# A change to a kernel

A Trainium2 kernel in Tile for eight cores. Each change is traced through the code before it is run; then its result is given, and at the end why.

## The inputs

From the reference program:

~~~python
D_MODEL = 1024
BATCH = 1
SEQ = 512
DEPTH = 1
D_MIX = D_MODEL
C_CONV = D_MIX // 4
C_POOL = D_MIX // 4
C_ATTN = D_MIX - C_CONV - C_POOL
DIFF_HEADS = 4
DIFF_HEAD_DIM = C_ATTN // (2 * DIFF_HEADS)
CONV_WIDTH = 31
POOL_WINDOWS = (2, 4, 8, 16)
POOL_GROUP = C_POOL // len(POOL_WINDOWS)
N_IN = 2 * C_CONV + C_POOL + 3 * C_ATTN
N_EXPERT_GROUPS = 4
EXPERTS_PER_GROUP = 4
N_EXPERTS = N_EXPERT_GROUPS * EXPERTS_PER_GROUP
D_EXPERT = D_MODEL // 4
MOE_TOP_K = 2
ATTN_BLOCK = 128
NORM_EPS = 1e-6
kernel_name = "hymba_conv_pool_diffattn_hmoe"
_drawn_inputs = setup_float32
def setup_float32(seed: int = 0) -> dict:
    key = jax.random.key(0)
    ks = iter(jax.random.split(key, 40))
    L = DEPTH
    def nrm(shape, scale):
        return jax.random.normal(next(ks), shape, jnp.float32) * scale
    def gain(shape):
        return 1.0 + nrm(shape, 0.02)
    return {
        "x": nrm((BATCH, SEQ, D_MODEL), 1.0),
        "attn_norm_g": gain((L, D_MODEL)),
        "w_in": nrm((L, D_MODEL, N_IN), D_MODEL ** -0.5),
        "conv_w": nrm((L, CONV_WIDTH, C_CONV), CONV_WIDTH ** -0.5),
        "conv_b": nrm((L, C_CONV), 0.02),
        "conv_ln_g": gain((L, C_CONV)),
        "conv_ln_b": nrm((L, C_CONV), 0.02),
        "conv_pw_w": nrm((L, C_CONV, C_CONV), C_CONV ** -0.5),
        "conv_pw_b": nrm((L, C_CONV), 0.02),
        "pool_w": nrm((L, len(POOL_WINDOWS), POOL_GROUP, POOL_GROUP), POOL_GROUP ** -0.5),
        "pool_scale": gain((L, C_POOL)),
        "q_norm_g": gain((L, DIFF_HEAD_DIM)),
        "k_norm_g": gain((L, DIFF_HEAD_DIM)),
        "lambda_q1": nrm((L, DIFF_HEAD_DIM), 0.1),
        "lambda_k1": nrm((L, DIFF_HEAD_DIM), 0.1),
        "lambda_q2": nrm((L, DIFF_HEAD_DIM), 0.1),
        "lambda_k2": nrm((L, DIFF_HEAD_DIM), 0.1),
        "attn_sub_norm_g": gain((L, 2 * DIFF_HEAD_DIM)),
        "w_out": nrm((L, D_MIX, D_MODEL), D_MIX ** -0.5),
        "ffn_norm_g": gain((L, D_MODEL)),
        "router_g_w": nrm((L, D_MODEL, N_EXPERT_GROUPS), D_MODEL ** -0.5),
        "router_g_b": nrm((L, N_EXPERT_GROUPS), 0.01),
        "router_e_w": nrm((L, D_MODEL, N_EXPERTS), D_MODEL ** -0.5),
        "router_e_b": nrm((L, N_EXPERTS), 0.01),
        "w_gate": nrm((L, N_EXPERTS, D_MODEL, D_EXPERT), D_MODEL ** -0.5),
        "w_up": nrm((L, N_EXPERTS, D_MODEL, D_EXPERT), D_MODEL ** -0.5),
        "w_down": nrm((L, N_EXPERTS, D_EXPERT, D_MODEL), D_EXPERT ** -0.5),
    }
def setup_float32(seed=0):
    import zlib
    import numpy as np
    out = dict(_drawn_inputs(seed))
    spreads = {}
    factors = {'conv_b': 4.198,
     'conv_ln_g': 26.146,
     'conv_ln_b': 25.375,
     'conv_pw_b': 18.929,
     'pool_scale': 21.121,
     'q_norm_g': 5.093,
     'k_norm_g': 4.612,
     'lambda_k1': 2.715,
     'attn_sub_norm_g': 17.171,
     'router_g_b': 64.0,
     'router_e_b': 54.403,
     'ffn_norm_g': 7.729}
    for name, (base, spread) in spreads.items():
        noise = np.random.default_rng([zlib.crc32(name.encode()), seed]).standard_normal(out[name].shape)
        drawn = base * np.exp(spread * noise) if base else spread * noise
        out[name] = __import__('jax').numpy.asarray(drawn.astype(out[name].dtype))
    for name, factor in factors.items():
        out[name] = (out[name] * factor).astype(out[name].dtype)
    return out
def setup_inputs():
    return {k: jnp.asarray(v).astype(jnp.bfloat16) for k, v in setup_float32(0).items()}
~~~

## The kernel

This version passes the check below. Parts that the changes do not touch are left out, as marked.

~~~python
import numpy as np
import ml_dtypes
import concourse.bass as bass
from concourse import mybir
BF = mybir.dt.bfloat16
F32 = mybir.dt.float32
FR = mybir.dt.float32r
AF = mybir.ActivationFunctionType
ALU = mybir.AluOpType
AX = mybir.AxisListType
ET = mybir.EngineType
EPS = 1e-6
NEG = -1.0e30
MESH = ("core_a", "core_b", "hbm")
def input_shard_spec():
    return {
        "w_gate": (None, MESH, None, None),
        "w_up": (None, MESH, None, None),
        "w_down": (None, MESH, None, None),
    }
def _core_constants():
    c = np.zeros((8, 128, 132), np.float32)
# ... lines 23 to 41 left out
def _sum_selectors():
    s = np.zeros((128, 4, 64), np.float32)
    for R in range(8):
        for i in range(16):
            for j in range(4):
                s[R * 16 + i, j, 16 * j + i] = 1.0
    return s.astype(ml_dtypes.bfloat16)
CHUNKS = ((0, 256), (256, 256), (512, 256), (768, 128), (896, 128))
def kernel(tc, ins, outs):
# ... lines 51 to 56 left out
    GROUPS = [list(range(8))]
# ... lines 58 to 61 left out
    ):
        def psum(tag, bufs, dtype=F32, shape=None):
            return pp.tile(shape or [128, 512], dtype, name=tag, tag=tag, bufs=bufs)
        def split(name, shape, src, eng=None):
            hi = sb.tile(shape, BF, name=name + "_h")
            lo = sb.tile(shape, BF, name=name + "_l")
            nc.scalar.copy(hi[:], src)
            (eng or nc.vector).tensor_tensor(lo[:], src, hi[:], ALU.subtract)
            return hi, lo
        early = tc.sbuf_pool(name="ea", bufs=1)
        ea = early.__enter__()
        x_sb = [ea.tile([128, 1024], BF, name=f"x{i}") for i in range(4)]
        wqkv = ea.tile([128, 8, 256], BF, name="wqkv")
        wcp = sb.tile([128, 8, 768], BF, name="wcp")
        x_own = sb.tile([128, 1024], BF, name="x_own")
        ident = sb.tile([128, 128], BF, name="ident")
        identf = sb.tile([128, 128], F32, name="identf")
        cst = sb.tile([128, 132], F32, name="cst")
        va = sb.tile([128, 128], BF, name="va")
        vb = sb.tile([128, 128], BF, name="vb")
        vec = sb.tile([128, 128], BF, name="vec")
        sgate = sb.tile([16, 256], BF, name="sgate")
        sel = sb.tile([128, 4, 64], BF, name="sel")
        w_out = sb.tile([128, 8, 1024], BF, name="w_out")
        w_pw = sb.tile([128, 2, 256], BF, name="w_pw")
        w_pool = sb.tile([128, 2, 128], BF, name="w_pool")
        wr = sb.tile([128, 8, 20], BF, name="wr")
        wrf = ea.tile([128, 8, 20], F32, name="wrf")
        wrh = sb.tile([128, 8, 20], BF, name="wrh")
        wrl = sb.tile([128, 8, 20], BF, name="wrl")
        rb = sb.tile([64, 20], BF, name="rb")
        wg = [sb.tile([128, 8, 256], BF, name=f"wg{e}") for e in range(2)]
        wu = [sb.tile([128, 8, 256], BF, name=f"wu{e}") for e in range(2)]
        e1_out = sb.tile([128, 8, 64], F32, name="e1_out")
        hfa = [sb.tile([128, 8, 4, 64], BF, name=f"hfa{i}") for i in range(2)]
        nla = sb.tile([128, 8, 64], F32, name="nla")
        gat = sb.tile([16, 8, 64], BF, name="gat")
        rs = [sb.tile([128, 4, w], BF, name=f"rs{c}") for c, (_, w) in enumerate(CHUNKS)]
        fin = [sb.tile([64, 8, 256], BF, name=f"fin{c}") for c in range(4)]
# ... lines 101 to 103 left out
        warm = sb.tile([128, 512], BF, name="warm")
# ... lines 105 to 109 left out
        nc.vector.memset(w_pool[:], 0.0)
        nc.gpsimd.memset(ident[:], 0.0)
        nc.gpsimd.affine_select(out=ident[:], in_=ident[:], pattern=[[-1, 128]], compare_op=ALU.not_equal, fill=1.0, base=0, channel_multiplier=1)
        nc.sync.dma_start(out=va[0:8, :], in_=ins["attn_norm_g"][0].rearrange("(k p) -> k p", p=128))
        nc.sync.dma_start(out=x_sb[0][:], in_=x[0, 0:128, :])
        apid = nc.scalar.partition_id()
        nc.scalar.dma_start(out=wqkv[:, :, 0:64], in_=wv[:, :, bass.ds(apid * 64 + 768, 64)])
        nc.scalar.dma_start(out=wqkv[:, :, 64:128], in_=wv[:, :, bass.ds(apid * 64 + 1280, 64)])
        nc.scalar.preload_act_table_set("natural_log_exp_and_others")
        for i in range(1, 4):
            nc.sync.dma_start(out=x_sb[i][:], in_=x[0, 128 * i:128 * i + 128, :])
        pid = nc.sync.partition_id()
        nc.sync.dma_start(out=wqkv[:, :, 128:256], in_=wv[:, :, bass.ds((pid // 2) * 128 + 1792, 128)])
        nc.sync.dma_start(out=vb[8:9, 0:64], in_=ins["q_norm_g"][0:1, :])
        nc.sync.dma_start(out=vb[8:9, 64:128], in_=ins["k_norm_g"][0:1, :])
        for n, nm in enumerate(("lambda_q1", "lambda_k1", "lambda_q2", "lambda_k2")):
            nc.sync.dma_start(out=vb[9 + n:10 + n, 0:64], in_=ins[nm][0:1, :])
        nc.sync.dma_start(out=cst[:], in_=cst_d[bass.ds(pid, 1), :, :].rearrange("o p k -> (o p) k"))
        nc.sync.dma_start(out=vec[16:78, :], in_=ins["conv_w"][0].rearrange("j (h p) -> (j h) p", p=128))
        def vec2(at, nm):
            nc.sync.dma_start(out=vec[at:at + 2, :], in_=ins[nm][0].rearrange("(k p) -> k p", p=128))
        def out_half(half):
            nc.sync.dma_start(out=w_out[:, 4 * half:4 * half + 4, :], in_=ins["w_out"][0, 512 * half:512 * half + 512, :].rearrange("(k p) n -> p k n", p=128))
        def pool_group(g):
            o = (g % 2) * 64
            nc.sync.dma_start(out=w_pool[o:o + 64, g // 2, o:o + 64], in_=ins["pool_w"][0, g, :, :])
        vec2(86, "pool_scale")
        nc.sync.dma_start(out=vec[88:89, :], in_=ins["attn_sub_norm_g"][0:1, :])
        nc.sync.dma_start(out=wcp[:], in_=wv[:, :, 0:768])
        nc.sync.dma_start(out=vec[8:16, :], in_=ins["ffn_norm_g"][0].rearrange("(k p) -> k p", p=128))
        vec2(78, "conv_b")
        vec2(80, "conv_ln_g")
        vec2(82, "conv_ln_b")
        vec2(84, "conv_pw_b")
        out_half(1)
        nc.sync.dma_start(out=x_own[0:64, :], in_=x[0, bass.ds(pid * 64, 64), :])
        pool_group(0)
        pool_group(1)
        out_half(0)
        pool_group(2)
        pool_group(3)
        nc.sync.dma_start(out=w_pw[:], in_=ins["conv_pw_w"][0].rearrange("(k p) n -> p k n", p=128))
        nc.sync.dma_start(out=wr[:, :, 0:4], in_=ins["router_g_w"][0].rearrange("(k p) n -> p k n", p=128))
        nc.sync.dma_start(out=wr[:, :, 4:20], in_=ins["router_e_w"][0].rearrange("(k p) n -> p k n", p=128))
        nc.sync.dma_start(out=rb[:, 0:4], in_=ins["router_g_b"][0, :].partition_broadcast(64))
        nc.sync.dma_start(out=rb[:, 4:20], in_=ins["router_e_b"][0, :].partition_broadcast(64))
        nc.sync.dma_start(out=sgate[:], in_=sg_d[bass.ds(pid, 1), :, :].rearrange("o p k -> (o p) k"))
        nc.sync.dma_start(out=sel[:], in_=sel_d[:, :, :])
        def late_loads():
            for t in wg + wu:
                nc.vector.memset(t[:, 0, 0:1], 0.0)
            for e in range(2):
                nc.sync.dma_start(out=wg[e][:], in_=ins["w_gate"][0, e].rearrange("(k p) n -> p k n", p=128))
                nc.sync.dma_start(out=wu[e][:], in_=ins["w_up"][0, e].rearrange("(k p) n -> p k n", p=128))
        tabs = ea.tile([128, 512], F32, name="tabs")
        epst = sb.tile([128, 1], F32, name="epst")
        ones_bf = sb.tile([128, 128], BF, name="ones_bf")
        ones_f = sb.tile([128, 128], F32, name="ones_f")
        eps64 = sb.tile([128, 2, 128], BF, name="eps64")
        epsf = sb.tile([128, 128], F32, name="epsf")
        blkr = sb.tile([128, 128], FR, name="blkr")
        ones_r = sb.tile([128, 128], FR, name="ones_r")
        identc = sb.tile([128, 128], F32, name="identc")
        blk = sb.tile([128, 128], F32, name="blk")
        shift = sb.tile([128, 128], BF, name="shift")
        xT = sb.tile([128, 8, 544], BF, name="xT")
        gA = sb.tile([128, 8], F32, name="gA")
        gB = sb.tile([128, 16], F32, name="gB")
        vecT = sb.tile([128, 128], F32, name="vecT")
        wh = ea.tile([128, 8, 256], BF, name="wh")
        wl = ea.tile([128, 8, 256], BF, name="wl")
        wf = ea.tile([128, 8, 128], F32, name="wf")
        st = sb.tile([128, 5, 4], F32, name="st")
        d1 = ea.tile([128, 544], FR, name="d1")
        dg = ea.tile([128, 512], BF, name="dg")
        eps2 = sb.tile([128, 1], F32, name="eps2")
        v_sb = ea.tile([128, 4, 128], FR, name="v_sb")
        qh = ea.tile([128, 512], BF, name="qh")
        ql = ea.tile([128, 512], BF, name="ql")
        kh = ea.tile([128, 2, 2, 256], BF, name="kh")
        o_sb = sb.tile([128, 512], F32, name="o_sb")
        hw = ea.tile([128, 8, 96], F32, name="hw")
        rown = sb.tile([128, 96], F32, name="rown")
        cw = sb.tile([128, 62], BF, name="cw")
        diag = [sb.tile([128, 31, 128], BF, name=f"diag{h}") for h in range(2)]
        p0 = ea.tile([128, 2, 96], F32, name="p0")
        sA = ea.tile([128, 2, 96], F32, name="sA")
        sB = ea.tile([128, 2, 96], F32, name="sB")
        sC = ea.tile([128, 2, 96], F32, name="sC")
        sD = ea.tile([128, 2, 96], F32, name="sD")
        dsum = sb.tile([128, 2, 64], F32, name="dsum")
        hTo = [sb.tile([128, 8, 96], BF, name=f"hTo{q}") for q in range(2)]
        cen = sb.tile([128, 256], FR, name="cen")
        cenf = sb.tile([128, 256], F32, name="cenf")
        yb = sb.tile([128, 2, 64], FR, name="yb")
        xc, ec, mixP = (sb.tile([128, 2, 64], F32, name=n) for n in ("xc", "ec", "mixP"))
        xq = sb.tile([128, 2, 64], BF, name="xq")
        rl = sb.tile([128, 64], F32, name="rl")
        oa = sb.tile([128, 4, 64], F32, name="oa")
        oq = sb.tile([128, 4, 64], BF, name="oq")
        ol = sb.tile([128, 256], F32, name="ol")
        mixA = sb.tile([128, 4, 64], F32, name="mixA")
        mixA2 = [sb.tile([128, 4, 64], BF, name=f"mixA{q}") for q in range(2)]
        mixP2 = [sb.tile([128, 2, 64], BF, name=f"mixP{q}") for q in range(2)]
        mixC2 = [sb.tile([128, 2, 64], BF, name=f"mixC{q}") for q in range(2)]
        sc = sb.tile([128, 2, 64], FR, name="sc")
        w_pwr = sb.tile([128, 2, 256], FR, name="w_pwr")
        dpl = [sb.tile([128, 2, 64], BF, name=f"dpl{q}") for q in range(2)]
        gpid = nc.gpsimd.partition_id()
        tpid = nc.tensor.partition_id()
        with tc.collective(
            replica_groups=GROUPS,
            shared_outs=[e1_out[:], hfa[0][:], hfa[1][:], gat[:], nla[:]] + [r[:] for r in rs] + [f[:] for f in fin],
            sems=5 + 2 * len(CHUNKS),
        ) as cc:
            sm = cc.sems
            def send(at, dst, src, **pat):
                inc = cc.remote_dma_broadcast_einops(dst, src, remote_sem=sm[at], **pat)
                cc.wait_inc(sm[at], inc, acquire=[dst])
            qk = [None, None]
            zv = psum("acc", 1)
            oT = None
            def cols(t, n, w):
                return t.rearrange("p (k o) -> p k o", o=1).to_broadcast([128, n, w])
            trs = {}
            def xpose(i):
                trs[i] = psum("tr", 2, BF, [128, 8, 128])
                for k in range(8):
                    nc.tensor.transpose(trs[i][:, k, :], x_sb[i][:, 128 * k:128 * k + 128], ident[:])
            def xevac(i):
                nc.vector.tensor_copy(xT[:, :, 32 + 128 * i:160 + 128 * i], trs[i][:])
            def fill(n):
                for _ in range(n):
                    nc.tensor.matmul(fz[:, 0:128], lhsT=warm[:, 0:128], rhs=warm[:, 0:128], start=True, stop=True)
            sqk = diag[1][:, 0:8, :].rearrange("p j n -> p (j n)")
            sqj = diag[0][:, 0:8, :]
            def rowsum_act(i):
                nc.scalar.activation(sqj, x_sb[i][:].rearrange("p (k n) -> p k n", k=8), AF.Square, accum_out=st[:, 1, i:i + 1])
            def rowsum_3():
                nc.vector.tensor_tensor_reduce(sqk, x_sb[3][:], x_sb[3][:], 1.0, 0.0, ALU.mult, ALU.add, st[:, 1, 3:4])
            def rowsum_dve(i):
                nc.vector.tensor_scalar(dg[:, 128 * i:128 * i + 128], identf[:], st[:, 1, i:i + 1], None, op0=ALU.mult)
                nc.vector.tensor_scalar(st[:, 0, i:i + 1], st[:, 1, i:i + 1], 1024.0 * EPS, None, op0=ALU.add)
            def qkproj(h, q, ks):
                if q == 0 and 0 in ks:
                    qk[h] = psum("mm", 3)
                for k in ks:
                    nc.tensor.matmul(qk[h][:, 0:256], lhsT=(wh, wl)[q][:, k, 0:128], rhs=xT[:, k, 32 + 256 * h:288 + 256 * h], start=(k == 0 and q == 0), stop=(k == 7 and q == 1))
            def vproj(q, i, ks=range(8)):
                for k in ks:
                    nc.tensor.matmul(zv[:, 128 * i:128 * i + 128], lhsT=xT[:, k, 32 + 128 * i:160 + 128 * i], rhs=(wh, wl)[q][:, k, 128:256], start=(q == 0 and i == 0 and k == 0), stop=(q == 1 and k == 7), skip_group_check=True)
            def vout():
                nc.vector.tensor_tensor(v_sb[:], zv[:].rearrange("p (i d) -> p i d", i=4), cols(st[:, 2, :], 4, 128), ALU.mult)
            nrm = {}
            def qk_sq(h):
                sq = wk.tile([128, 256], FR, name="sq")
                nc.scalar.activation(sq[:], qk[h][:, 0:256], AF.Square)
                nrm[h] = sq
            def qk_ssm(h):
                ssm = psum("ms", 2)
                for q in range(2):
                    nc.tensor.matmul(ssm[:, 0:256], lhsT=eps64[:, q, :], rhs=dg[:, 256 * h:256 * h + 256], start=(q == 0), stop=False)
                nc.tensor.matmul(ssm[:, 0:256], lhsT=blkr[:], rhs=nrm[h][:], start=False, stop=True)
                rr = wk.tile([128, 256], F32, name="rr")
                nc.scalar.activation(rr[:], ssm[:, 0:256], AF.Ln, bias=eps2[:], scale=1.0 / 64)
                nc.scalar.activation(rr[:], rr[:], AF.Exp, scale=-0.5)
                nrm[h] = rr
            def qk_n(h):
                hs = slice(256 * h, 256 * h + 256)
                qn = wk.tile([128, 256], F32, name="qn")
                nc.vector.scalar_tensor_tensor(qn[:], qk[h][:, 0:256], gB[:, 8:9], nrm[h][:], ALU.mult, ALU.mult)
                nrm[h] = qn
            def qk_hl(h):
                hs = slice(256 * h, 256 * h + 256)
                nc.scalar.copy(qh[:, hs], nrm[h][:])
                nc.vector.tensor_tensor(ql[:, hs], nrm[h][:], qh[:, hs], ALU.subtract)
            ks_p = {}
            def qk_shift(h):
                hs = slice(256 * h, 256 * h + 256)
                ksp = psum("ms", 2)
                nc.tensor.matmul(ksp[:, 0:256], lhsT=shift[:], rhs=qh[:, hs], start=True, stop=True)
                nc.tensor.matmul(ksp[:, 256:512], lhsT=shift[:], rhs=ql[:, hs], start=True, stop=True, skip_group_check=True)
                ks_p[h] = ksp
            def qk_k(h):
                nc.scalar.copy(kh[:, :, h, :], ks_p[h][:].rearrange("p (q t) -> p q t", q=2))
            def vrstd():
                nc.scalar.activation(st[:, 2, :], st[:, 0, :], AF.Ln, scale=1.0 / 1024)
                nc.scalar.activation(st[:, 2, :], st[:, 2, :], AF.Exp, scale=-0.5)
            def diag_rows(i):
                nc.scalar.activation(d1[:, 32 + 128 * i:160 + 128 * i], identf[:], AF.Copy, scale=st[:, 0, i:i + 1])
            att = {}
            def att_s(i):
                n = 128 * (i + 1)
                S = psum("mm", 3)
                khf = kh[:].rearrange("p q h t -> p q (h t)")
                qs = slice(128 * i, 128 * i + 128)
                nc.tensor.matmul(S[:, 0:n], lhsT=qh[:, qs], rhs=khf[:, 0, 0:n], start=True, stop=False)
                nc.tensor.matmul(S[:, 0:n], lhsT=qh[:, qs], rhs=khf[:, 1, 0:n], start=False, stop=False)
                nc.tensor.matmul(S[:, 0:n], lhsT=ql[:, qs], rhs=khf[:, 0, 0:n], start=False, stop=True)
                att[i] = S
            def att_m(i):
                n = 128 * (i + 1)
                ss = att[i]
                mx = wk.tile([128, 4], F32, name="mx", bufs=4)
                nc.vector.tensor_tensor_reduce(ss[:, 0:n], att[i][:, 0:n], tabs[:, 512 - n:512], 1.0, 3.0e38, ALU.add, ALU.min, mx[:, 0:1])
                att[i] = (ss, mx)
            def att_p(i):
                n = 128 * (i + 1)
                ss, mx = att[i]
                P = ea.tile([128, n], FR, name=f"P{i}")
                nc.scalar.activation(P[:, 0:n], ss[:, 0:n], AF.Exp, bias=mx[:, 0:1], scale=-1.0, accum_out=mx[:, 1:2])
                att[i] = (P, mx)
            def att_d(i):
                P, mx = att[i]
                D = ea.tile([128, 128], FR, name=f"D{i}")
                nc.vector.reciprocal(mx[:, 2:3], mx[:, 1:2])
                nc.vector.tensor_scalar(D[:], identc[:], mx[:, 2:3], None, op0=ALU.mult)
                att[i] = (P, D)
            def att_t(i):
                P, D = att[i]
                tp = [psum("tr", 2, F32, [128, 4, 128])]
                if i == 3:
                    tp.append(psum("mm", 3, F32, [128, 4, 128]))
                for b in range(i + 1):
                    nc.tensor.matmul(tp[b // 2 if i == 3 else 0][:, b, :], lhsT=P[:, 128 * b:128 * b + 128], rhs=D[:], start=True, stop=True, skip_group_check=True)
                att[i] = tp
            pT = ea.tile([128, 4, 512], FR, name="pT")
            def att_e(i):
                tp = att[i]
                to = lambda b, n: pT[:, b:b + n, 128 * i:128 * i + 128]
                if i < 2:
                    nc.vector.tensor_copy(to(0, i + 1), tp[0][:, 0:i + 1, :])
                elif i == 2:
                    nc.scalar.copy(to(0, 3), tp[0][:, 0:3, :])
                else:
                    nc.scalar.copy(to(0, 2), tp[0][:, 0:2, :])
                    nc.vector.tensor_copy(to(2, 2), tp[1][:, 2:4, :])
            def att_o(half):
                o = oT[half]
                for b in range(2 * half + 2):
                    at = max(128 * b, 256 * half)
                    nc.tensor.matmul(o[:, at - 256 * half:256], lhsT=v_sb[:, b, :], rhs=pT[:, b, at:256 * half + 256], start=(b == 0), stop=(b == 2 * half + 1), skip_group_check=True)
            lp = sb.tile([128, 2], F32, name="lp")
            le = sb.tile([128, 2], F32, name="le")
            coef = sb.tile([128, 1], F32, name="coef")
            subg = sb.tile([128, 1], F32, name="subg")
            uc = {}
            def conv_h():
                nc.gpsimd.tensor_tensor(hw[:], xT[:, :, bass.ds(gpid * 64, 96)], cols(gA[:], 8, 96), ALU.mult)
                nc.gpsimd.tensor_copy(hTo[0][:], hw[:])
                nc.gpsimd.tensor_tensor(hTo[1][:], hw[:], hTo[0][:], ALU.subtract)
            def conv_vec():
                vpt = psum("ms", 2, BF, [128, 1024])
                nc.tensor.transpose(vpt[:, 0:128], vec[:], ident[:])
                nc.vector.tensor_copy(vecT[:], vpt[:, 0:128])
                nc.vector.tensor_copy(cw[:], vecT[:, 16:78])
            def conv_diag(h, js):
                n = len(js)
                src = cw[:].rearrange("p (j h) -> p j h", h=2)[:, js[0]:js[0] + n, h:h + 1].to_broadcast([128, n, 128])
                nc.gpsimd.affine_select(out=diag[h][:, js[0]:js[0] + n, :], in_=src, pattern=[[0, n], [-1, 128]], compare_op=ALU.is_equal, fill=0.0, base=0, channel_multiplier=1)
            def conv_rstd():
                msx = psum("ms", 2)
                nc.tensor.matmul(msx[:, 0:96], lhsT=ones_r[:], rhs=d1[:, bass.ds(tpid * 64, 96)], start=True, stop=True)
                uc["msx"] = msx
            def rown_act():
                nc.scalar.activation(rown[:], uc["msx"][:, 0:96], AF.Ln, scale=1.0 / 1024)
                nc.scalar.activation(rown[:], rown[:], AF.Exp, scale=-0.5)
            def conv_ag(t, ks=range(8)):
                nm = "ag" if t > 1 else "av"
                if t % 2 == 0 and 0 in ks:
                    uc[nm] = psum("mm", 3)
                o = 96 * t
                for k in ks:
                    for q in range(2):
                        nc.tensor.matmul(uc[nm][:, o:o + 96], lhsT=wcp[:, k, 128 * t:128 * t + 128], rhs=hTo[q][:, k, :], start=(t % 2 == 0 and k == 0 and q == 0), stop=(k == 7 and q == 1), skip_group_check=True)
            def conv_pp(t):
                if t == 0:
                    uc["pp"] = psum("mm", 3)
                for k in range(8):
                    for q in range(2):
                        nc.tensor.matmul(uc["pp"][:, 96 * t + 16:96 * t + 96], lhsT=wcp[:, k, 512 + 128 * t:640 + 128 * t], rhs=hTo[q][:, k, 16:96], start=(t == 0 and k == 0 and q == 0), stop=(k == 7 and q == 1), skip_group_check=True)
            def rb3(n):
                return rown[:].rearrange("p (o t) -> p o t", o=1).to_broadcast([128, n, 96])
            agn = ea.tile([128, 2, 96], F32, name="agn")
            eg = ea.tile([128, 2, 96], F32, name="eg")
            uf = ea.tile([128, 2, 96], F32, name="uf")
            u = [sb.tile([128, 2, 96], BF, name=f"u{q}") for q in range(2)]
            def conv_sig():
                gv = uc["ag"][:, 192:384].rearrange("p (a t) -> p a t", a=2)
                nc.vector.tensor_tensor(agn[:], gv, rb3(2), ALU.mult)
                nc.vector.tensor_scalar(eg[:], agn[:], -43.0, None, op0=ALU.max)
                nc.scalar.activation(eg[:], eg[:], AF.Exp, scale=-1.0)
                nc.scalar.activation(eg[:], eg[:], AF.Ln, bias=1.0)
                nc.scalar.activation(eg[:], eg[:], AF.Exp, scale=-1.0)
            def conv_sig2():
                nc.vector.tensor_tensor(eg[:], eg[:], rb3(2), ALU.mult)
            ov = e1_out[:].rearrange("p (h m) t -> p h m t", m=2)
            ta = [sb.tile([128, 64], F32, name=f"ta{q}") for q in range(2)]
            def conv_taps_dve(js):
                for j in js:
                    w1 = vecT[:, 17 + 2 * j:18 + 2 * j]
                    if j < 2:
                        nc.vector.tensor_scalar(ta[j][:], uf[:, 1, 2 + j:66 + j], w1, vecT[:, 79:80] if j == 0 else None, op0=ALU.mult, **({"op1": ALU.add} if j == 0 else {}))
                    else:
                        nc.vector.scalar_tensor_tensor(ta[j % 2][:], uf[:, 1, 2 + j:66 + j], w1, ta[j % 2][:], ALU.mult, ALU.add)
            def conv_u():
                nc.vector.tensor_tensor(uf[:], uc["av"][:, 0:192].rearrange("p (a t) -> p a t", a=2), eg[:], ALU.mult)
                nc.scalar.copy(u[0][:], uf[:])
                conv_taps_dve(range(0, 2))
                nc.vector.tensor_tensor(u[1][:], uf[:], u[0][:], ALU.subtract)
            NDT = 10
            def conv_taps(t, js=range(31), qs=range(2)):
                if 0 in qs:
                    uc[f"cp{t}"] = psum("mm", 3)
                cp = uc[f"cp{t}"]
                for q in qs:
                    for j in js:
                        nc.tensor.matmul(cp[:, 0:64], lhsT=diag[t][:, j, :], rhs=u[q][:, t, 2 + j:66 + j], start=(j == js[0] and q == 0), stop=(j == 30 and q == 1), skip_group_check=True)
            def centre(s2):
                if s2 == 0:
                    uc["xcp"] = psum("ms", 2)
                for t in range(2):
                    nc.tensor.matmul(uc["xcp"][:, 64 * t:64 * t + 64], lhsT=cen[:, (t != s2) * 128:(t != s2) * 128 + 128], rhs=yb[:, s2, :], start=(t == 0 and s2 == 0), stop=(s2 == 1), skip_group_check=True)
            with tc.manual_schedule(engines={ET.PE, ET.Activation, ET.DVE, ET.Pool}):
                wps = psum("mm", 3)
                for _ in range(8):
                    nc.tensor.matmul(wps[:], lhsT=warm[:, 0:128], rhs=warm[:], start=True, stop=True)
                nc.vector.memset(epst[:], EPS)
                nc.vector.memset(eps2[:], EPS * EPS)
                nc.vector.memset(ones_bf[:], 1.0)
                nc.vector.memset(ones_f[:], 1.0)
                nc.vector.memset(epsf[:], EPS / 16)
                nc.vector.tensor_copy(eps64[:, 0, :], epsf[:])
                nc.vector.tensor_tensor(eps64[:, 1, :], epsf[:], eps64[:, 0, :], ALU.subtract)
                nc.vector.memset(cenf[:, 128:256], -1.0 / 256)
                nc.vector.memset(blk[:], 0.0)
                nc.vector.memset(blk[0:64, 0:64], 1.0)
                nc.vector.memset(blk[64:128, 64:128], 1.0)
                nc.vector.tensor_copy(blkr[:], blk[:])
                nc.vector.tensor_copy(ones_r[:], ones_f[:])
                nc.vector.memset(xT[:, :, 0:32], 0.0)
                nc.vector.tensor_scalar(d1[:, 0:32], ones_f[:, 0:32], 1.0 / 128, None, op0=ALU.mult)
                nc.vector.memset(shift[:], 0.0)
                nc.vector.tensor_copy(identf[:], ident[:])
                nc.vector.tensor_scalar(shift[:, 0:64], identf[:, 64:128], -0.125, None, op0=ALU.mult)
                nc.vector.tensor_scalar(cenf[:, 0:128], identf[:], 1.0, -1.0 / 256, op0=ALU.mult, op1=ALU.add)
                nc.gpsimd.iota(tabs[:], pattern=[[-1, 512]], base=384, channel_multiplier=1, allow_small_or_imprecise_dtypes=True)
                nc.gpsimd.affine_select(out=tabs[:], in_=tabs[:], pattern=[[-1, 512]], compare_op=ALU.is_ge, fill=-NEG, base=384, channel_multiplier=1)
                vps = psum("ms", 2, BF, [128, 1024])
                nc.tensor.transpose(vps[:, 0:128], va[:], ident[:])
                nc.vector.tensor_copy(gA[:], vps[:, 0:8])
                xpose(0)
                xevac(0)
                rowsum_act(0)
                rowsum_act(1)
                def w_hi(k):
                    if k < 6:
                        nc.scalar.activation(wh[:, k, 0:128], wqkv[:, k, 0:128], AF.Copy, scale=gA[:, k:k + 1])
                def w_lo(k):
                    nc.vector.scalar_tensor_tensor(wl[:, k, 0:128], wqkv[:, k, 0:128], gA[:, k:k + 1], wh[:, k, 0:128], ALU.mult, ALU.subtract)
                for k in range(8):
                    w_hi(k)
                nc.gpsimd.tensor_tensor(wf[:, 6:8, :], wqkv[:, 6:8, 0:128], cols(gA[:, 6:8], 2, 128), ALU.mult)
                nc.gpsimd.tensor_copy(wh[:, 6:8, 0:128], wf[:, 6:8, :])
                nc.gpsimd.tensor_tensor(wl[:, 6:8, 0:128], wf[:, 6:8, :], wh[:, 6:8, 0:128], ALU.subtract)
                xpose(1)
                xevac(1)
                xpose(2)
                w_lo(0)
                w_lo(1)
                xevac(2)
                xpose(3)
                rowsum_act(2)
                for k in range(2, 6):
                    w_lo(k)
                xevac(3)
                nc.gpsimd.tensor_tensor(wf[:], wqkv[:, :, 128:256], cols(gA[:], 8, 128), ALU.mult)
                nc.gpsimd.tensor_copy(wh[:, :, 128:256], wf[:])
                nc.gpsimd.tensor_tensor(wl[:, :, 128:256], wf[:], wh[:, :, 128:256], ALU.subtract)
                conv_h()
                qkproj(0, 0, range(0, 8))
                qkproj(0, 1, range(0, 8))
                rowsum_dve(0)
                rowsum_dve(1)
                rowsum_3()
                qk_sq(0)
                qkproj(1, 0, range(0, 3))
                qk_ssm(0)
                vpb = psum("ms", 2, BF, [128, 1024])
                nc.tensor.transpose(vpb[:, 0:128], vb[:], ident[:])
                nc.vector.tensor_copy(gB[:], vpb[:, 0:16])
                nc.vector.tensor_tensor(lp[:, 0:1], gB[:, 9:10], gB[:, 10:11], ALU.mult)
                nc.vector.tensor_tensor(lp[:, 1:2], gB[:, 11:12], gB[:, 12:13], ALU.mult)
                qk_n(0)
                rowsum_dve(2)
                rowsum_dve(3)
                qkproj(1, 0, range(3, 8))
                qkproj(1, 1, range(0, 8))
                qk_sq(1)
                qk_hl(0)
                nc.vector.tensor_copy(cen[:], cenf[:])
                nc.vector.tensor_scalar(tabs[:], tabs[:], cst[:, 0:1], None, op0=ALU.mult)
                vproj(0, 0)
                qk_ssm(1)
# ... lines 514 to 517 left out
                lps = psum("ms", 2)
                nc.tensor.matmul(lps[:, 0:2], lhsT=ones_f[:], rhs=lp[:], start=True, stop=True)
                qk_hl(1)
                vproj(0, 2)
                att_s(0)
                att_s(1)
                att_m(0)
                att_m(1)
                vproj(0, 3, range(0, 4))
                qk_shift(1)
                vproj(0, 3, range(4, 8))
                nc.scalar.activation(le[:], lps[:, 0:2], AF.Exp)
                for i in range(3):
                    diag_rows(i)
                qk_k(1)
                nc.vector.scalar_tensor_tensor(coef[:], le[:, 0:1], 0.2, le[:, 1:2], ALU.add, ALU.subtract)
                nc.vector.scalar_tensor_tensor(coef[:], coef[:], cst[:, 2:3], cst[:, 1:2], ALU.mult, ALU.add)
                nc.vector.tensor_scalar(identc[:], identf[:], coef[:], None, op0=ALU.mult)
                vproj(1, 0)
                conv_vec()
                nc.vector.tensor_scalar(subg[:], vecT[:, 88:89], 0.8, None, op0=ALU.mult)
                for js in (range(0, 16), range(16, 31)):
                    conv_diag(0, js)
                conv_diag(1, range(NDT, 31))
                nc.gpsimd.tensor_copy(w_pwr[:], w_pw[:])
                att_s(2)
                att_p(0)
                att_p(1)
                vrstd()
                diag_rows(3)
                att_m(2)
                att_d(0)
                att_s(3)
                conv_rstd()
                att_p(2)
# ... lines 553 to 589 left out
                nc.vector.tensor_tensor(p0[:, :, 16:96], uc["pp"][:, 0:192].rearrange("p (a t) -> p a t", a=2)[:, :, 16:96], rown[:, 16:96].rearrange("p (o t) -> p o t", o=1).to_broadcast([128, 2, 80]), ALU.mult)
                nc.gpsimd.tensor_tensor(sA[:, :, 18:96], p0[:, :, 18:96], p0[:, :, 17:95], ALU.add)
                nc.gpsimd.tensor_tensor(sB[:, :, 20:96], sA[:, :, 20:96], sA[:, :, 18:94], ALU.add)
                nc.gpsimd.tensor_tensor(sC[:, 1, 24:96], sB[:, 1, 24:96], sB[:, 1, 20:92], ALU.add)
                nc.gpsimd.tensor_tensor(sD[64:128, 1, 32:96], sC[64:128, 1, 32:96], sC[64:128, 1, 24:88], ALU.add)
                icn = cst[:, 4:132].rearrange("p (a b) -> p a b", a=2)
                nc.gpsimd.tensor_tensor(dsum[0:64, 0, :], sA[0:64, 0, 32:96], icn[0:64, 0, :], ALU.mult)
# ... lines 597 to 605 left out
                def x1(k):
                    return x1v[k // 4][:, k % 4, :]
                def mix_out(m, hl, at, qs=range(2)):
                    for k, q in ((k, q) for q in qs for k in range(8)):
                        nc.tensor.matmul(x1(k), lhsT=w_out[:, m, 128 * k:128 * k + 128], rhs=hl[q][:, at, :], start=False, stop=False, skip_group_check=True)
                nc.vector.tensor_tensor(oa[:], ov[:, :, 0, :], ov[:, :, 1, :], ALU.add)
                nc.scalar.activation(oq[:], oa[:], AF.Square)
                conv_taps_dve(range(2, NDT))
                nc.vector.tensor_tensor(ta[0][:], ta[0][:], ta[1][:], ALU.add)
                conv_taps(0, qs=(0,))
                conv_taps(0, range(0, 16), (1,))
# ... lines 617 to 622 left out
                nc.scalar.copy(mixA2[0][:], mixA[:])
                nc.vector.tensor_scalar(yb[:, 0, :], uc["cp0"][:, 0:64], vecT[:, 78:79], None, op0=ALU.add)
                conv_taps(1, range(NDT, 31))
                nc.vector.tensor_tensor(yb[:, 1, :], uc["cp1"][:, 0:64], ta[0][:], ALU.add)
                nc.vector.tensor_tensor(mixA2[1][:], mixA[:], mixA2[0][:], ALU.subtract)
                centre(0)
# ... lines 629 to 638 left out
                for t in range(2):
                    for q in range(2):
                        nc.tensor.matmul(ypp[:, 64 * t:64 * t + 64], lhsT=w_pool[:, t, :], rhs=dpl[q][:, t, :], start=(t == 0 and q == 0), stop=(q == 1), skip_group_check=True)
                mix_out(4, mixA2, 0, qs=(1,))
                mix_out(5, mixA2, 1)
                nc.scalar.activation(rl[:], vp[:, 0:64], AF.Ln, bias=epst[:], scale=1.0 / 256)
                nc.scalar.activation(rl[:], rl[:], AF.Exp, scale=-0.5)
                for t in range(2):
                    nc.vector.tensor_scalar(xc[:, t, :], xcv[:, t, :], vecT[:, 80 + t:81 + t], None, op0=ALU.mult)
                nc.vector.tensor_tensor(mixP[:], ypp[:, 0:128].rearrange("p (a b) -> p a b", a=2), cols(vecT[:, 86:88], 2, 64), ALU.mult)
                nc.gpsimd.tensor_copy(mixP2[0][:], mixP[:])
# ... lines 650 to 663 left out
                for t in range(2):
                    nc.vector.scalar_tensor_tensor(sc[:, t, :], xc[:, t, :], vecT[:, 82 + t:83 + t], ec[:, t, :], ALU.add, ALU.mult)
                pwp = [psum("ms", 2), psum("mm", 3)]
                for k in range(2):
                    for t in range(2):
                        nc.tensor.matmul(pwp[t][:, 0:64], lhsT=w_pwr[:, k, 128 * t:128 * t + 128], rhs=sc[:, k, :], start=(k == 0), stop=(k == 1))
                nc.scalar.activation(mixC2[0][:, 0, :], pwp[0][:, 0:64], AF.Identity, bias=vecT[:, 84:85])
                nc.vector.tensor_scalar(mixC2[0][:, 1, :], pwp[1][:, 0:64], vecT[:, 85:86], None, op0=ALU.add)
                for t in (0, 1):
                    nc.vector.scalar_tensor_tensor(mixC2[1][:, t, :], pwp[t][:, 0:64], vecT[:, 84 + t:85 + t], mixC2[0][:, t, :], ALU.add, ALU.subtract)
                mix_out(3, mixP2, 1, qs=(1,))
                for m in range(2):
                    for k in range(8):
                        nc.tensor.matmul(x1(k), lhsT=w_out[:, m, 128 * k:128 * k + 128], rhs=mixC2[0][:, m, :], start=False, stop=False, skip_group_check=True)
                for b in range(2):
                    for m in range(2):
                        for k in range(4 * b, 4 * b + 4):
                            nc.tensor.matmul(x1(k), lhsT=w_out[:, m, 128 * k:128 * k + 128], rhs=mixC2[1][:, m, :], start=False, stop=(m == 1), skip_group_check=True)
            early.__exit__(None, None, None)
            late = tc.sbuf_pool(name="la", bufs=1)
            la = late.__enter__()
            wd = [la.tile([128, 2, 1024], BF, name=f"wd{e}") for e in range(2)]
            for e in range(2):
                nc.sync.dma_start(out=wd[e][:], in_=ins["w_down"][0, e].rearrange("(k p) n -> p k n", p=128))
            keep = tc.manual_schedule(engines={ET.PE, ET.Activation, ET.DVE, ET.Pool})
            keep.__enter__()
            xh = la.tile([128, 8, 64], BF, name="xh")
            xl = la.tile([128, 8, 64], BF, name="xl")
            xsq = [la.tile([128, 4, 64], BF, name=f"xsq{i}") for i in range(2)]
            xg = [sb.tile([128, 4, 64], BF, name=f"xg{i}") for i in range(2)]
# ... lines 694 to 706 left out
            nl = sb.tile([128, 64], F32, name="nl")
            nlc = sb.tile([64, 1], F32, name="nlc")
# ... lines 709 to 715 left out
            def resid():
                for k in range(8):
                    nc.tensor.matmul(fps[k // 4][0:64, 128 * (k % 4):128 * (k % 4) + 128], lhsT=xh[:, k, :], rhs=ident[:], start=(k % 4 == 0), stop=False, skip_group_check=True)
            def logits(n, part, w):
                for k in range(8):
                    nc.tensor.matmul(lg[0:64, 0:20], lhsT=part[:, k, :], rhs=w[:, k, :], start=(n == 0 and k == 0), stop=(n == 2 and k == 7), skip_group_check=True)
            for n, (part, w) in enumerate(((xh, wrh), (xh, wrl), (xl, wrh))):
                if n < 2:
                    logits(n, part, w)
            resid()
            gates = sb.tile([64, 16], BF, name="gates")
            def router():
                lo = sb.tile([64, 20], F32, name="lo")
                nc.vector.scalar_tensor_tensor(lo[:], lg[0:64, 0:20], nlc[:], rb[:], ALU.mult, ALU.add)
                r8 = sb.tile([64, 16], F32, name="r8")
                nc.vector.reduce_max(r8[:, 0:1], lo[:, 0:4], axis=AX.X)
                nc.vector.tensor_scalar(r8[:, 1:2], r8[:, 0:1], -1.0, None, op0=ALU.mult)
                gex = sb.tile([64, 4], F32, name="gex")
                nc.scalar.activation(gex[:], lo[:, 0:4], AF.Exp, bias=r8[:, 1:2], accum_out=r8[:, 2:3])
                pen = sb.tile([64, 4], F32, name="pen")
                nc.vector.tensor_scalar(pen[:], lo[:, 0:4], r8[:, 0:1], NEG, op0=ALU.is_lt, op1=ALU.mult)
                lm = sb.tile([64, 4, 4], F32, name="lm")
                nc.vector.tensor_tensor(lm[:], lo[:, 4:20].rearrange("p (g e) -> p g e", g=4), pen[:].rearrange("p (g o) -> p g o", o=1).to_broadcast([64, 4, 4]), ALU.add)
                lm2 = lm[:].rearrange("p g e -> p (g e)")
                m8 = sb.tile([64, 8], F32, name="m8")
                nc.vector.max(m8[:], lm2)
                nc.vector.tensor_scalar(r8[:, 3:4], m8[:, 0:1], -1.0, None, op0=ALU.mult)
                ee = sb.tile([64, 16], F32, name="ee")
                nc.scalar.activation(ee[:], lm2, AF.Exp, bias=r8[:, 3:4])
                gu = sb.tile([64, 16], F32, name="gu")
                nc.vector.scalar_tensor_tensor(gu[:], lm2, m8[:, 1:2], ee[:], ALU.is_ge, ALU.mult, accum_out=r8[:, 4:5])
                nc.vector.tensor_tensor(r8[:, 5:6], r8[:, 4:5], r8[:, 2:3], ALU.mult)
                nc.vector.reciprocal(r8[:, 6:7], r8[:, 5:6])
                nc.vector.tensor_scalar(gates[:], gu[:], r8[:, 6:7], None, op0=ALU.mult)
            gbc = []
            pend = []
# ... lines 752 to 754 left out
            if True:
                for e in range(2):
                    for ft in range(2):
                        gp = psum("mm", 3)
                        up = psum("mm", 3)
                        early_gate = e == 0 and ft == 0
                        for kk, (w, p), ks in ([(kk, wp, range(4 * kk, 4 * kk + 4)) for kk in range(2) for wp in ((wg, gp), (wu, up))] if early_gate else [(1, wp, range(8)) for wp in ((wg, gp), (wu, up))]):
                            for k in ks:
                                nc.tensor.matmul(p[:], lhsT=w[e][:, k, 128 * ft:128 * ft + 128], rhs=hfa[k // 4][:, :, k % 4, :], start=(k == 0), stop=(k == 7))
                                if early_gate and w is wu and k == 5:
                                    gtp = psum("ms", 2, BF, [128, 8, 128])
                                    nc.tensor.transpose(gtp[0:16, 0, 0:64], gates[:], ident[0:64, 0:64])
                                    gT = sb.tile([16, 64], BF, name="gT")
                                    nc.vector.tensor_copy(gT[:], gtp[0:16, 0, 0:64])
                                    send(3, gat[:], gT[:], repeat="R e t -> S e R t")
                            if early_gate and kk == 0 and w is wg:
                                logits(2, xl, wrh)
                                router()
                            if e == 0 and ft == 1 and w is wg:
                                for q in range(2):
                                    gb = psum("ms", 2)
                                    nc.tensor.matmul(gb[:], lhsT=sgate[:, 128 * q:128 * q + 128], rhs=gat[:].rearrange("e r t -> e (r t)"), start=True, stop=True)
                                    gbps.append(gb)
                        sg = la.tile([128, 512], BF, name="sg", tag="sg", bufs=2)
                        gn = la.tile([128, 512], F32, name="gn", tag="gn", bufs=2)
                        nc.vector.tensor_tensor(gn[:], gp[:], nlf, ALU.mult)
                        nc.scalar.activation(sg[:], gn[:], AF.Silu)
                        for gb in gbps:
                            gs = la.tile([128, 512], BF, name=f"gbc{len(gbc)}")
# ... lines 784 to 786 left out
                        pend.append((e, ft, sg, up))
                        if e == 0 and ft == 0:
                            continue
                        for e_, ft_, sg, up in pend:
                            sgg = la.tile([128, 512], BF, name="sgg", tag="sgg", bufs=2)
                            nc.vector.tensor_tensor(sgg[:], sg[:], gbc[e_][:], ALU.mult)
                            a = la.tile([128, 4, 128], BF, name=f"act{e_}{ft_}")
# ... lines 794 to 798 left out
            def down(c, mid=None):
                at, w = CHUNKS[c]
                ysb = la.tile([128, 4, w], BF, name=f"ysb{w}", tag=f"ysb{w}", bufs=2)
                yps = [psum("mm", 3) for _ in range(2)]
                order = [(n, j) for n in range(4) for j in range(4)] if c == 0 else [(n, j) for j in range(4) for n in range(4)]
                for at_, (n, j) in enumerate(order):
                    if at_ == 4 and mid is not None:
                        collect(mid)
                    nc.tensor.matmul(yps[j // 2][:, w * (j % 2):w * (j % 2) + w], lhsT=act[n][:, j, :], rhs=wd[n // 2][:, n % 2, at:at + w], start=(n == 0 and j % 2 == 0), stop=(n == 3), skip_group_check=True)
                for jj in range(2):
                    eng = nc.vector.tensor_copy if jj else nc.scalar.copy
                    eng(ysb[:, 2 * jj:2 * jj + 2, :], yps[jj][:, 0:2 * w].rearrange("p (a b) -> p a b", a=2))
                send(5 + c, rs[c][:], ysb[:], rearrange="R (S i) j d -> S (R i) j d")
            def collect(c):
                fp = fps[c // 2][0:64, 256 * (c % 2):256 * (c % 2) + 256]
                for r in range(len(CHUNKS)):
                    at, w = CHUNKS[r]
                    if at // 256 == c:
                        for j in range(4):
                            nc.tensor.matmul(fp[:, at % 256:at % 256 + w], lhsT=sel[:, j, :], rhs=rs[r][:, j, :], start=False, stop=(j == 3), skip_group_check=True)
                fo = wk.tile([64, 256], BF, name="fo")
                nc.vector.tensor_copy(fo[:], fp)
                send(5 + len(CHUNKS) + c, fin[c][:], fo[:], repeat="R p d -> S p R d")
                nc.sync.dma_start(out=out[0, :, 256 * c:256 * c + 256].rearrange("(r t) d -> t r d", t=64), in_=fin[c][:])
            down(0)
            down(1)
# ... lines 825 to 827 left out
            for c in range(2, 4):
                collect(c)
            keep.__exit__(None, None, None)
            late.__exit__(None, None, None)
~~~

## The check

Each version is built for the chip and then run in the instruction-level simulator with its race detector on. The run must end, and the outputs must be finite and agree with the reference within bounds. A version can fail by a data race, a semaphore race, a deadlock, NaN or inf, wrong values, a read of memory that it has not written, or a refusal by the build. The simulator fills memory that was never written with NaN and refuses most reads of bytes that still belong to an earlier tile. Tile gives a tile its slot at its first write; tiles of one tag take their slots in the order in which the code first writes them, while other ready work may be reordered; a deadlock over slots is found when the kernel is built. The race detector takes semaphore waits and drains, with what follows from them, as order. Queue order serves between TensorE's matmuls and transposes, except in the row-tile case below; on another engine it does not order a compute instruction's write after an earlier compute instruction's read, whatever the distance. It also counts as data races, when nothing orders them, two engines on one PSUM bank and 32-partition quadrant, reads included; two matmuls from different row tiles of one tiling mode into one bank and quadrant; and two Pool instructions in which different Q7 cores both read or both write the same 16 partitions, the cores being counted from each operand's start partition. A wait on an engine's compute instruction covers its earlier compute instructions. Most reads of SBUF or PSUM bytes last written under another tensor's name are refused, padding included.

## Change 1, to the kernel above

~~~diff
--- before.py
+++ after.py
@@ -116,9 +116,10 @@
         nc.scalar.dma_start(out=wqkv[:, :, 0:64], in_=wv[:, :, bass.ds(apid * 64 + 768, 64)])
         nc.scalar.dma_start(out=wqkv[:, :, 64:128], in_=wv[:, :, bass.ds(apid * 64 + 1280, 64)])
         nc.scalar.preload_act_table_set("natural_log_exp_and_others")
-        for i in range(1, 4):
+        nc.sync.dma_start(out=x_sb[1][:], in_=x[0, 128:256, :])
+        pid = nc.sync.partition_id()
+        for i in range(2, 4):
             nc.sync.dma_start(out=x_sb[i][:], in_=x[0, 128 * i:128 * i + 128, :])
-        pid = nc.sync.partition_id()
         nc.sync.dma_start(out=wqkv[:, :, 128:256], in_=wv[:, :, bass.ds((pid // 2) * 128 + 1792, 128)])
         nc.sync.dma_start(out=vb[8:9, 0:64], in_=ins["q_norm_g"][0:1, :])
         nc.sync.dma_start(out=vb[8:9, 64:128], in_=ins["k_norm_g"][0:1, :])
@@ -432,7 +433,7 @@
                     nc.tensor.matmul(uc["xcp"][:, 64 * t:64 * t + 64], lhsT=cen[:, (t != s2) * 128:(t != s2) * 128 + 128], rhs=yb[:, s2, :], start=(t == 0 and s2 == 0), stop=(s2 == 1), skip_group_check=True)
             with tc.manual_schedule(engines={ET.PE, ET.Activation, ET.DVE, ET.Pool}):
                 wps = psum("mm", 3)
-                for _ in range(8):
+                for _ in range(3):
                     nc.tensor.matmul(wps[:], lhsT=warm[:, 0:128], rhs=warm[:], start=True, stop=True)
                 nc.vector.memset(epst[:], EPS)
                 nc.vector.memset(eps2[:], EPS * EPS)
@@ -441,27 +442,21 @@
                 nc.vector.memset(epsf[:], EPS / 16)
                 nc.vector.tensor_copy(eps64[:, 0, :], epsf[:])
                 nc.vector.tensor_tensor(eps64[:, 1, :], epsf[:], eps64[:, 0, :], ALU.subtract)
-                nc.vector.memset(cenf[:, 128:256], -1.0 / 256)
                 nc.vector.memset(blk[:], 0.0)
                 nc.vector.memset(blk[0:64, 0:64], 1.0)
                 nc.vector.memset(blk[64:128, 64:128], 1.0)
                 nc.vector.tensor_copy(blkr[:], blk[:])
-                nc.vector.tensor_copy(ones_r[:], ones_f[:])
-                nc.vector.memset(xT[:, :, 0:32], 0.0)
-                nc.vector.tensor_scalar(d1[:, 0:32], ones_f[:, 0:32], 1.0 / 128, None, op0=ALU.mult)
-                nc.vector.memset(shift[:], 0.0)
                 nc.vector.tensor_copy(identf[:], ident[:])
-                nc.vector.tensor_scalar(shift[:, 0:64], identf[:, 64:128], -0.125, None, op0=ALU.mult)
-                nc.vector.tensor_scalar(cenf[:, 0:128], identf[:], 1.0, -1.0 / 256, op0=ALU.mult, op1=ALU.add)
                 nc.gpsimd.iota(tabs[:], pattern=[[-1, 512]], base=384, channel_multiplier=1, allow_small_or_imprecise_dtypes=True)
                 nc.gpsimd.affine_select(out=tabs[:], in_=tabs[:], pattern=[[-1, 512]], compare_op=ALU.is_ge, fill=-NEG, base=384, channel_multiplier=1)
+                xpose(0)
+                xevac(0)
+                xpose(1)
                 vps = psum("ms", 2, BF, [128, 1024])
                 nc.tensor.transpose(vps[:, 0:128], va[:], ident[:])
                 nc.vector.tensor_copy(gA[:], vps[:, 0:8])
-                xpose(0)
-                xevac(0)
+                xevac(1)
                 rowsum_act(0)
-                rowsum_act(1)
                 def w_hi(k):
                     if k < 6:
                         nc.scalar.activation(wh[:, k, 0:128], wqkv[:, k, 0:128], AF.Copy, scale=gA[:, k:k + 1])
@@ -472,14 +467,14 @@
                 nc.gpsimd.tensor_tensor(wf[:, 6:8, :], wqkv[:, 6:8, 0:128], cols(gA[:, 6:8], 2, 128), ALU.mult)
                 nc.gpsimd.tensor_copy(wh[:, 6:8, 0:128], wf[:, 6:8, :])
                 nc.gpsimd.tensor_tensor(wl[:, 6:8, 0:128], wf[:, 6:8, :], wh[:, 6:8, 0:128], ALU.subtract)
-                xpose(1)
-                xevac(1)
+                qkproj(0, 0, range(0, 4))
                 xpose(2)
                 w_lo(0)
                 w_lo(1)
                 xevac(2)
+                qkproj(0, 0, range(4, 8))
                 xpose(3)
-                rowsum_act(2)
+                rowsum_act(1)
                 for k in range(2, 6):
                     w_lo(k)
                 xevac(3)
@@ -487,12 +482,19 @@
                 nc.gpsimd.tensor_copy(wh[:, :, 128:256], wf[:])
                 nc.gpsimd.tensor_tensor(wl[:, :, 128:256], wf[:], wh[:, :, 128:256], ALU.subtract)
                 conv_h()
-                qkproj(0, 0, range(0, 8))
                 qkproj(0, 1, range(0, 8))
                 rowsum_dve(0)
                 rowsum_dve(1)
                 rowsum_3()
                 qk_sq(0)
+                rowsum_act(2)
+                nc.vector.memset(cenf[:, 128:256], -1.0 / 256)
+                nc.vector.tensor_copy(ones_r[:], ones_f[:])
+                nc.vector.memset(xT[:, :, 0:32], 0.0)
+                nc.vector.tensor_scalar(d1[:, 0:32], ones_f[:, 0:32], 1.0 / 128, None, op0=ALU.mult)
+                nc.vector.memset(shift[:], 0.0)
+                nc.vector.tensor_scalar(shift[:, 0:64], identf[:, 64:128], -0.125, None, op0=ALU.mult)
+                nc.vector.tensor_scalar(cenf[:, 0:128], identf[:], 1.0, -1.0 / 256, op0=ALU.mult, op1=ALU.add)
                 qkproj(1, 0, range(0, 3))
                 qk_ssm(0)
                 vpb = psum("ms", 2, BF, [128, 1024])
@@ -534,13 +536,13 @@
                 nc.vector.scalar_tensor_tensor(coef[:], coef[:], cst[:, 2:3], cst[:, 1:2], ALU.mult, ALU.add)
                 nc.vector.tensor_scalar(identc[:], identf[:], coef[:], None, op0=ALU.mult)
                 vproj(1, 0)
+                att_s(2)
                 conv_vec()
                 nc.vector.tensor_scalar(subg[:], vecT[:, 88:89], 0.8, None, op0=ALU.mult)
                 for js in (range(0, 16), range(16, 31)):
                     conv_diag(0, js)
                 conv_diag(1, range(NDT, 31))
                 nc.gpsimd.tensor_copy(w_pwr[:], w_pw[:])
-                att_s(2)
                 att_p(0)
                 att_p(1)
                 vrstd()
@@ -761,7 +763,7 @@
                         for kk, (w, p), ks in ([(kk, wp, range(4 * kk, 4 * kk + 4)) for kk in range(2) for wp in ((wg, gp), (wu, up))] if early_gate else [(1, wp, range(8)) for wp in ((wg, gp), (wu, up))]):
                             for k in ks:
                                 nc.tensor.matmul(p[:], lhsT=w[e][:, k, 128 * ft:128 * ft + 128], rhs=hfa[k // 4][:, :, k % 4, :], start=(k == 0), stop=(k == 7))
-                                if early_gate and w is wu and k == 5:
+                                if early_gate and w is wu and k == 7:
                                     gtp = psum("ms", 2, BF, [128, 8, 128])
                                     nc.tensor.transpose(gtp[0:16, 0, 0:64], gates[:], ident[0:64, 0:64])
                                     gT = sb.tile([16, 64], BF, name="gT")
~~~

### Trace

1. Hunks in order.
 - Sync queue: `pid = nc.sync.partition_id()` moves ahead of the x_sb[2] and x_sb[3] loads; x_sb[1] is loaded by a line of its own.
 - Warm-up matmuls into `wps` (tag mm): 8 to 3.
 - Setup: the writes of `cenf`, `ones_r`, `xT[:, :, 0:32]`, `d1[:, 0:32]` and `shift` leave the start; `xpose(0)`, `xpose(1)` precede `vps` (tags tr, ms); `xevac(1)` follows the gA copy; `rowsum_act(1)` leaves.
 - `qkproj(0, 0, ...)` is split 0-3 and 4-7 around `xpose(2)`; `rowsum_act(1)` replaces `rowsum_act(2)`.
 - After `conv_h()` and `qk_sq(0)`: `rowsum_act(2)`, then the removed setup writes.
 - `att_s(2)` moves ahead of `conv_vec()` (tag mm).
 - Gate transpose at k == 7 instead of k == 5 (tag ms, `gT`, `gat`, sm[3]).

2. Sync loads. x_sb[1] gets rows 128:256, i=2 rows 256:384, i=3 rows 384:512: the same four blocks. The first use of `pid`, `(pid // 2) * 128 + 1792`, comes after its new definition. Closed.

3. Warm-up. Each of the 3 matmuls has start=True and stop=True on the same whole bank, and no printed line reads `wps`. Fewer repeats leave no unread group open. Closed.

4. tr and ms slots. Does `xpose(2)` starve? trs[0] and trs[1] fill the two tr slots; `xevac(0)` is on DVE before anything that needs trs[2], so its slot frees. `xpose(3)` takes the slot that `xevac(1)` frees. `xevac(1)` follows the gA copy, which needs only the PE transpose of va, issued already. No cycle.

5. Split projection. `qkproj(0,0,range(0,4))` reads xT columns 32:288, that is blocks 0 and 1, both evacuated by then. It reads wh[:, 0..3] from `w_hi`, whose scale gA is written before. k=0 opens the group with start, k=7,q=1 stops it; the transposes between go to tr tiles, which cannot share a live tile's bank. `qk[0]` is created once, since 0 is in the first range only. Closed.

6. Row sums. `rowsum_dve(1)` reads st[:,1,1:2] after `rowsum_act(1)`; `rowsum_dve(2)` comes after `qk_n(0)`, later than `rowsum_act(2)`. `qk_ssm(0)` uses dg[:, 0:256], blkr, eps64 and eps2, and all of those writers stay in place. Closed.

7. Each delayed write against its first reader.
 - `cenf`: read by `nc.vector.tensor_copy(cen[:], cenf[:])`, later. 
 - `shift`: read by `qk_shift`, whose printed call is later.
 - `ones_r` and `d1[:, 0:32]`: read by `conv_rstd()`, much later.
 - `xT[:, :, 0:32]`: is there a reader before the new memset? `conv_h()` is called earlier and runs `nc.gpsimd.tensor_tensor(hw[:], xT[:, :, bass.ds(gpid * 64, 96)], ...)`.

8. By core, with 96 columns from 64·gpid: core 0 reads 0:96, core 1 reads 64:160, core 3 reads 192:288, core 7 reads 448:544. `xevac(i)` writes 32+128i to 160+128i, so 32:544 in all. Cores 1 to 7 stay inside that. Core 0 also reads 0:32, the causal halo before token 0, whose only printed writer is the memset.

9. Could the memset still run first? It is traced after `conv_h()`, so Tile records it as a write after that read. DVE must then wait for the Pool read: the order is pinned to the wrong side on every schedule. Could a left-out line fill the bytes? xT is created after lines 105 to 109, and the span from its creation to `conv_h()` is printed with no other write to columns 0:32. Core 0 therefore reads unwritten bytes, which the simulator has filled with NaN. `hw` goes to `hTo[0]` and `hTo[1]`, then into `conv_ag`, so the values are used.

10. Does the new wait also make a cycle? `conv_h` needs `xevac(3)`, gA and earlier Pool work, all ahead of the memset on DVE or fed by DMA. No deadlock ahead of the read.

11. `att_s(2)`: mm tiles run wps, qk[0], qk[1], S0, S1, S2. S2 takes the third slot, whose reads (`qk_sq(1)`, and `qk_n(1)`, which is in left-out lines if the order is kept) precede `qk_hl(1)`. kh for h=1 comes from `qk_k(1)`, already traced. Closed as far as printed.

12. Gate transpose: ks is 0-3 for kk=0 and 4-7 for kk=1. With w is wu, k == 7 fires once, at the end, after `router()` wrote gates. `gat` is read only at ft == 1. Closed.

13. Weighing: one fault, certain on core 0 under any order, is the Pool read of xT columns 0:32 before their memset. NaN further on is its consequence; the read itself comes first. The forecast is a refusal or failure over a read of memory never written.

Verdict before the run: it reads memory that it has not written, or goes out of bounds (chance of passing: 3 in 100).

### Result

The version read memory that it had not written, or went out of bounds.

~~~text
concourse.bass_interp.WorkerFailure: Worker process crashed during simulation: 1 (exit code 1)
Worker 1 raised RuntimeError: Attempt to read data for sbuf tensor xT_212 (id: 59) accessed memory that's partially uninitialized
~~~

## Trying a fix

Steps 7 to 9 found this fault: `xT_212` is `xT`, and the partially uninitialized read is `conv_h()` taking columns 0:32 on core 0 before their memset. The message prints neither columns nor how Worker 1 maps to `gpid`. Only that memset must precede `conv_h()`.

~~~diff
--- before.py
+++ after.py
@@ -482,4 +482,5 @@
                 nc.gpsimd.tensor_copy(wh[:, :, 128:256], wf[:])
                 nc.gpsimd.tensor_tensor(wl[:, :, 128:256], wf[:], wh[:, :, 128:256], ALU.subtract)
+                nc.vector.memset(xT[:, :, 0:32], 0.0)
                 conv_h()
                 qkproj(0, 1, range(0, 8))
@@ -491,5 +492,4 @@
                 nc.vector.memset(cenf[:, 128:256], -1.0 / 256)
                 nc.vector.tensor_copy(ones_r[:], ones_f[:])
-                nc.vector.memset(xT[:, :, 0:32], 0.0)
                 nc.vector.tensor_scalar(d1[:, 0:32], ones_f[:, 0:32], 1.0 / 128, None, op0=ALU.mult)
                 nc.vector.memset(shift[:], 0.0)
~~~

The memset now precedes `conv_h()` in the code and follows `xevac(3)` on DVE, so the Pool read waits for it and columns 0:544 are all written. It waits for nothing new and takes no slot or space. The other delayed writes still precede their printed readers. What remains is a fault hidden by this one, in the split projection, the earlier `att_s(2)` or a left-out line; none shows in print. Chance of passing: 91 in 100.

The patched version passed the check.

The run confirms that the moved memset cures the fault; the patched version was not run on a chip. It gives up one part of the change: this memset no longer follows `qk_sq(0)`, though it stays out of the start. The change's other hunks passed only together, so none is proven alone.

## Why change 1 failed

Most reads of bytes that nothing has written are refused, this one by Pool included; the check names such a read among the ways to fail. Tile takes its order from the code: a write traced after a read waits for that read. Before the change the memset stood among the set-up writes, ahead of `conv_h()`, so the Pool read waited for it and found zeros in the padding.

The results on a chip could be wrong too (not run): on the core with `gpid` 0 the stale bytes go through `hw` into `hTo` and `conv_ag`, and a later memset cannot change `hTo`. The convolution's causal padding for the first tokens would be whatever SBUF held.

The trace in hindsight. The forecast was right, and steps 7 to 9, which decided it, hold. The refusal bears out step 9's reading that no other line fills the bytes, and with only the memset moved it is gone. Neither run confirms that core 0 raised the error, since how workers map to cores is not printed. The close of step 11 on `qk_n(1)` rested partly on left-out lines; the patched version keeps the early `att_s(2)`, the split projection, the three warm-ups and the transpose at `k == 7`, so the closings of steps 3, 5, 11 and 12 hold under the check. No second fault showed.

To carry over. When set-up writes are moved later, find the first reader of each moved range, working out a core-dependent slice for every core, the first one's padding included. A memset traced after its reader is ordered behind it and cannot supply the bytes.
